# A change to a kernel

A Trainium2 kernel in raw Bass. Each change is traced through the code before it is run; then its result is given, and at the end why.

## The inputs

From the reference program:

~~~python
D_MODEL = 1024
BATCH = 1
SEQ = 512
DEPTH = 2
N_HEADS = 16
N_KV_HEADS = 2
HEAD_DIM = 64
GROUP = N_HEADS // N_KV_HEADS
ROT_DIM = HEAD_DIM // 4
ROPE_THETA = 500000.0
WINDOW = 128
BLOCK = 128
CONV_CH = D_MODEL // 2
CONV_WIDTH = 31
D_FF = -(-(8 * D_MODEL) // (3 * 256)) * 256
EPS = 1e-6
Q_W = N_HEADS * HEAD_DIM
KV_W = N_KV_HEADS * HEAD_DIM
IN_W = Q_W + 2 * KV_W + 2 * CONV_CH + 2 * D_MODEL
SPLITS = tuple(int(s) for s in np.cumsum([Q_W, KV_W, KV_W, CONV_CH, CONV_CH, D_MODEL])[:])
DEPTH_2 = 1
CHUNK = 128
RET_HEADS = 4
RET_DK = 128
RET_DV = 256
RET_QK_W = RET_HEADS * RET_DK
RET_V_W = RET_HEADS * RET_DV
SGU_GROUPS = 4
SGU_W = 1024
SGU_GW = SGU_W // SGU_GROUPS
D_FF_2 = 2816
CONV_W = 3
ROPE_BASE = 10000.0
IN_SPLITS = (RET_QK_W, RET_QK_W, RET_V_W, RET_V_W, SGU_W, SGU_W, D_MODEL, D_MODEL)
IN_W_2 = sum(IN_SPLITS)
_drawn_inputs = setup_inputs
def setup_inputs(seed=0):
    out = dict(first_inputs(seed))
    for name, value in second_inputs(seed + 1).items():
        if name != "x":
            out[name + "_2"] = value
    return out
def setup_inputs(seed=0):
    import zlib
    import numpy as np
    out = dict(_drawn_inputs(seed))
    spreads = {}
    factors = {'norm_mix': 3.009,
     'q_norm': 8.0,
     'k_norm': 8.0,
     'sinks': 18.089,
     'conv_ln_g': 3.41,
     'conv_ln_b': 3.681,
     'sgu_ln_b_2': 20.338,
     'b_spatial_2': 19.359,
     'conv_b_2': 4.06,
     'sgu_ln_g_2': 5.611,
     'g_post_mix_2': 3.79,
     'g_pre_ffn_2': 3.029,
     'g_post_ffn_2': 4.334}
    for name, (base, spread) in spreads.items():
        noise = np.random.default_rng([zlib.crc32(name.encode()), seed]).standard_normal(out[name].shape)
        drawn = base * np.exp(spread * noise) if base else spread * noise
        out[name] = __import__('jax').numpy.asarray(drawn.astype(out[name].dtype))
    for name, factor in factors.items():
        out[name] = (out[name] * factor).astype(out[name].dtype)
    return out
~~~

## The kernel

This version passes the check below. Parts that the changes do not touch are left out, as marked.

~~~python
from contextlib import ExitStack, contextmanager
import concourse.bass as bass
from concourse import mybir
import numpy as np
ALU = mybir.AluOpType
ACT = mybir.ActivationFunctionType
F32 = mybir.dt.float32
F32R = mybir.dt.float32r
P = 128
D = 1024
T = 512
KT = D // P
TB = T // P
DEPTH = 2
HEADS, KV_HEADS, HD = 16, 2, 64
QT = HEADS * HD // P
CONV_CH, TAPS = 512, 31
CT = CONV_CH // P
# ... lines 19 to 21 left out
EPS = 1e-6
# ... lines 23 to 26 left out
CH = 2048
# ... lines 28 to 37 left out
L_UG, L_KV, L_QG, L_GB, L_CO, L_OUT, L_GU, L_DOWN = 4, 2, 8, 4, 2, 4, 22, 16
L_CHUNKS = L_UG + L_KV + L_QG + L_GB + L_CO + L_OUT + L_GU + L_DOWN
S_SV, S_U, S_SGU, S_RET, S_AR, S_RO, S_OUT, S_UP, S_DOWN = 4, 4, 8, 12, 4, 4, 4, 22, 11
# ... lines 41 to 48 stand in the diff
B_N = B_CV + 8 * FT
class Loops:
# ... lines 51 to 54 left out
    def count(self, sem):
        if sem.name not in self.counts:
            self.counts[sem.name] = Count(self.eng, sem)
        return self.counts[sem.name]
    @contextmanager
    def loop(self, start, end):
        key = (self.name, self.n_loops)
        self.n_loops += 1
        strides = self.strides.setdefault(key, {})
        with self.eng.Fori(start, end) as i:
            outer = {k: (c.base, c.n) for k, c in self.counts.items()}
            for k, c in self.counts.items():
                if strides.get(k, 0):
                    c.base, c.n = self.eng.snap(c.base + c.n + (i - start) * strides[k]), 0
            before = {k: c.n for k, c in self.counts.items()}
            yield i
            for k, c in self.counts.items():
                strides[k] = c.n - before.get(k, 0)
        for k, c in self.counts.items():
            base, n = outer.get(k, (0, 0))
            c.base, c.n = base, n + (end - start) * strides[k]
class Count:
    def __init__(self, eng, sem):
        self.eng, self.sem, self.base, self.n = eng, sem, 0, 0
    def up(self, by=1):
        self.n += by
        return by
    def skip(self, by=1):
        self.n += by
    def next(self, by=1):
        self.n += by
        return self.base + self.n
    def now(self, back=0):
        return self.base + (self.n - back)
def program(nc, W, X, CONST, PARL, PARS, ROPE1, ROPE2, SGT, DIST, GOUT, OUT, strides):
    with ExitStack() as ctx:
        def sb(name, shape, dt=F32):
            return ctx.enter_context(nc.sbuf_tensor(name, shape, dt))
        raw = sb("w_raw", [P, 2, CH])
        whi = sb("w_hi", [P, 2, CH], F32R)
# ... lines 95 to 103 stand in the diff
        tB = sb("tB", [P, T + 2])
        tC = sb("tC", [P, T])
        tD = sb("tD", [P, T])
# ... lines 107 to 111 left out
        rt = sb("rstd_col", [P, TB])
        mv = sb("mean_var", [P, TB, 2])
        sm = sb("small", [P, 6, 8])
# ... lines 115 to 126 stand in the diff
        acth, actl = phase(("act_hi", [P, FT, T], F32R), ("act_lo", [P, FT, T], F32R))
        (ga, y, apad, qr, _, kd, _, va, _, pr, pt, _, rope1) = phase(
# ... lines 129 to 159 left out
        def psum(name, shape):
            return ctx.enter_context(nc.psum_tensor(name, shape, F32))
        mm = [psum("mm0", [P, T]), psum("mm1", [P, T])]
        sp = [psum("sp0", [P, 4, 256]), psum("sp1", [P, 4, 256])]
        spf = [t[:, :, :].rearrange("p a b -> p (a b)") for t in sp]
        ob = psum("ob", [P, T])
        mi = psum("misc", [P, T])
        def sem(name):
            return ctx.enter_context(nc.semaphore(name))
# ... lines 169 to 173 left out
        s_cst = sem("constants_loaded")
        s_par = sem("params_loaded")
# ... lines 176 to 178 left out
        s_whi = sem("w_hi_ready")
        s_w = sem("w_ready")
        s_mm = sem("tile_ready")
        s_half = sem("half_done")
        s_mmf = sem("tile_taken")
        s_ms = sem("misc_ready")
        s_msf = sem("misc_taken")
        s_fn = sem("scalar_value")
        s_val = sem("vector_value")
        s_in = sem("in_ready")
        s_sub = sem("operand_ready")
        s_rot = sem("vector_to_pe")
        s_sqq = sem("head_squares")
        s_sq = sem("square_ready")
        s_sum = sem("square_added")
        s_sqv = sem("square_for_vector")
        s_zs = sem("sum_zeroed")
        s_zero = sem("padding_zeroed")
        s_q = sem("q_ready")
        s_kv = sem("kv_ready")
        s_s = sem("scores_ready")
# ... lines 200 to 204 left out
        s_kt = sem("k_turned")
# ... lines 206 to 213 left out
        s_r2 = sem("root_squared")
        s_po = sem("pool_own")
        s_pt = sem("pt_ready")
        s_pc = sem("turned_probs_copied")
        s_o = sem("o_ready")
        s_of = sem("o_taken")
        s_ga = sem("gate_ready")
        s_ao = sem("scalar_own")
        s_do = sem("vector_own")
        s_gel = sem("gelu_ready")
# ... lines 224 to 228 left out
        s_out = sem("stored")
        s_free = sem("squares_used")
# ... lines 231 to 236 stand in the diff
            return og[:, 2 * hd + b // 2, b % 2 * DV:b % 2 * DV + DV]
        kv_rows = [slice(kv * HD, (kv + 1) * HD) for kv in range(2)]
        TH = T // 2
        gout = sq[:, :, :].rearrange("p a t -> p (a t)")
        up_banks = [(mm[0][:], mm[1][:]), (spf[0][:, 0:T], spf[0][:, T:2 * T])]
        four = (*up_banks[0], *up_banks[1])
# ... lines 243 to 251 stand in the diff
            if isinstance(m, int):
                return t[:, m, lo:hi]
            return t[:, bass.ds(m, 1), lo:hi].rearrange("p a t -> p (a t)")
        def col(t, c):
            return t[:, c:c + 1] if isinstance(c, int) else t[:, bass.ds(c, 1)]
        def r32(ap):
            return ap.bitcast(F32)
        block = ctx.enter_context(nc.Block())
        @block.sync
        def _(e):
            L = Loops(e, "sp", strides)
            w_free, raw_q, k_in, k_turned = (L.count(s) for s in (s_w, s_qr, s_kr, s_kt))
# ... lines 264 to 269 left out
            def load(n, slot, cols=CH):
                e.wait_ge(s_w, w_free.next())
                e.dma_start(raw[:, slot, 0:cols],
                            W[bass.ds(n, 1), :, 0:cols].rearrange("a p c -> (a p) c")).then_inc(s_raw[slot], 16)
            def stage(n0, pairs, cols=(CH, CH)):
                with L.loop(0, pairs) as i:
                    for c in range(2):
                        load(n0 + i * 2 + c, c, cols[c])
# ... lines 278 to 292 left out
            e.dma_start(cst[:], CONST[:]).then_inc(s_cst, 16)
            with L.loop(0, DEPTH) as l:
                n = e.snap(l * L_CHUNKS)
                w_free.skip(1)
                e.wait_ge(s_in, l * (2 * KT) + KT)
# ... lines 298 to 303 stand in the diff
                load(n + 6, 0)
                load(n + 7, 1)
# ... lines 306 to 308 left out
                e.wait_ge(s_kt, k_turned.next())
# ... lines 310 to 321 left out
            n = DEPTH * L_CHUNKS
            w_free.skip(1)
            e.wait_ge(s_mmf, DEPTH * L_MM + 2)
# ... lines 325 to 331 stand in the diff
            e.wait_ge(s_mmf, DEPTH * L_MM + 8 + 8 + 8 + 16 + 2)
            e.dma_start(rope2[:], ROPE2[:]).then_inc(s_tab2, 16)
# ... lines 334 to 350 left out
            for j in range(2 * TB):
                b, cs = j // 2, slice(j % 2 * T, j % 2 * T + T)
# ... lines 353 to 356 left out
        def _(e):
            L = Loops(e, "pool", strides)
            sq_in, added, zeroed = L.count(s_sq), L.count(s_sum), L.count(s_zs)
            zero, own = L.count(s_zero), L.count(s_po)
            guess, scale = L.count(s_qx), L.count(s_qn)
            e.sem_inc(s_sum, 2)
# ... lines 363 to 373 stand in the diff
                e.tensor_tensor(t, r, r, ALU.mult).then_inc(s_po, own.up())
                e.wait_ge(s_po, own.now())
                e.tensor_tensor(t, t, mean, ALU.mult).then_inc(s_po, own.up())
                e.wait_ge(s_po, own.now())
                L.park(s_idle)
                e.tensor_scalar(t, t, -0.5, 1.5, ALU.mult, ALU.add).then_inc(s_po, own.up())
# ... lines 380 to 385 stand in the diff
                e.wait_ge(s_mmf, l * L_MM + 2)
                L.park(s_idle)
# ... lines 388 to 393 left out
        def _(e):
            L = Loops(e, "act", strides)
            whi_out, tiles, half, taken = L.count(s_whi), L.count(s_mm), L.count(s_half), L.count(s_mmf)
            raws = [L.count(s_raw[0]), L.count(s_raw[1])]
# ... lines 398 to 404 stand in the diff
            tiles.skip(1)
            taken.skip(2)
            misc_taken.skip(1)
            def prep(slot, cols=CH, after_half=False):
                e.wait_ge(s_raw[slot], raws[slot].next(16))
                if after_half:
                    e.wait_ge(s_half, half.next())
                else:
                    e.wait_ge(s_mm, tiles.now())
                e.activation(whi[:, slot, 0:cols], raw[:, slot, 0:cols], ACT.Copy).then_inc(s_whi, whi_out.up())
# ... lines 415 to 422 left out
            def inverse_root(src, dst, signal=None):
                e.activation(src, src, ACT.Ln).then_inc(s_ao, own.up())
                e.wait_ge(s_ao, own.now())
                told = signal or fn
                e.activation(dst, src, ACT.Exp, scale=-0.5).then_inc(told.sem, told.up())
            def hi(dst, src, scale=1.0):
# ... lines 429 to 434 stand in the diff
                e.wait_ge(s_ao, own.now())
                e.activation(kr, ks, ACT.Exp, scale=-0.5).then_inc(s_ao, own.up())
                e.wait_ge(s_ao, own.now())
                e.activation(ks, kr, ACT.Square).then_inc(s_r2, r2.up())
# ... lines 439 to 443 left out
            def exps(s, h):
# ... lines 445 to 448 left out
                for n in range(TB):
# ... lines 450 to 452 left out
                    last = e.activation(p, p, ACT.Exp, bias=ng[:, j:j + 1], accum_out=ls[:, j:j + 1])
                last.then_inc(s_e, ex.up())
            def normalise(h):
                e.wait_ge(s_rl, dens.next())
                for n in range(TB):
                    p = pr[:, h, n, (P if n == 0 else 0):256]
                    last = e.activation(p, p, ACT.Copy, scale=rl[:, 4 * h + n:4 * h + n + 1])
# ... lines 460 to 467 left out
            def scale_guess():
                e.wait_ge(s_hm, means.next())
                e.activation(qs[:, 1, :], qs[:, 0, :], ACT.Ln).then_inc(s_ao, own.up())
                e.wait_ge(s_ao, own.now())
                e.activation(qs[:, 1, :], qs[:, 1, :], ACT.Exp, scale=-0.5).then_inc(s_qx, guess.up())
            def first_hi(ks):
                for k in ks:
                    hi(xh[:, k, :], x[:, k, :], pars[:, B_G0 + k:B_G0 + k + 1])
            def first_square(ks):
# ... lines 477 to 482 stand in the diff
            e.wait_ge(s_xk[0], 16)
            first_hi((1,))
# ... lines 485 to 496 left out
            e.wait_ge(s_rest, 16)
            prep_rest()
# ... lines 499 to 504 stand in the diff
                e.activation(rstd[:], ems, ACT.Ln).then_inc(s_ao, own.up())
                e.wait_ge(s_ao, own.now())
                e.activation(rstd[:], rstd[:], ACT.Exp, scale=-0.5).then_inc(s_fn, fn.up())
                up_gate(0, CH // 2)
                up_gate(1, CH // 2)
                tiles.skip(1)
# ... lines 511 to 517 stand in the diff
                taken.skip(1)
                prep(1)
                head_root()
                up_gate(0)
                e.wait_ge(s_kt, k_turned.next())
# ... lines 523 to 595 left out
                with L.loop(0, L_OUT // 2) as i:
                    for c in range(2):
                        for d in range(2):
# ... lines 599 to 601 left out
                                prep(c)
                            e.wait_ge(s_sum, added.next())
# ... lines 604 to 609 stand in the diff
                def gated(m, c, cols=CH):
                    tiles.skip(2)
                    prep(c, cols)
                    e.wait_ge(s_mmf, taken.next())
                    e.activation(tC[:], tA[:, 0:T], ACT.Silu).then_inc(s_fn, fn.up())
# ... lines 615 to 622 left out
                def down(m, d, cols=HALF):
# ... lines 624 to 628 left out
                    e.wait_ge(s_sum, added.next())
# ... lines 630 to 632 left out
                with L.loop(0, KT // 2 - 1) as i:
                    down(i * 2, 0)
# ... lines 635 to 647 stand in the diff
                        prep(1)
                    e.wait_ge(s_mmf, taken.next())
# ... lines 650 to 657 stand in the diff
                for d in range(2):
# ... lines 659 to 662 left out
                    e.activation(us[:, 2 * c + d, :], us[:, 2 * c + d, :], ACT.Gelu_apprx_tanh).then_inc(s_fn, fn.up())
# ... lines 664 to 690 left out
            def v_hi(hd, b):
                e.wait_ge(s_vc, centred.next())
                hi(rvh[:, b, :], values(hd, b))
            def head_squares():
# ... lines 695 to 700 stand in the diff
                inverse_root(sq[:, 0, :], sq[:, 1, :])
# ... lines 702 to 843 left out
        def _(e):
            L = Loops(e, "dve", strides)
            whi_in, w_out, tiles, taken = L.count(s_whi), L.count(s_w), L.count(s_mm), L.count(s_mmf)
            misc, misc_taken, fn, val = L.count(s_ms), L.count(s_msf), L.count(s_fn), L.count(s_val)
            in_out, sub, rot, own = L.count(s_in), L.count(s_sub), L.count(s_rot), L.count(s_do)
            zs, zero, qo, scores = (L.count(s) for s in (s_zs, s_zero, s_q, s_s))
            mxs, ex, probs = (L.count(s) for s in (s_m, s_e, s_p))
            r2, ogs, sqq = L.count(s_r2), L.count(s_og), L.count(s_sqq)
# ... lines 852 to 858 stand in the diff
            e.sem_inc(s_do, 1)
            w_out.skip(2)
# ... lines 861 to 864 left out
            TT, TS, STT = e.tensor_tensor, e.tensor_scalar, e.scalar_tensor_tensor
# ... lines 866 to 868 left out
            def prep(slot, cols=CH, first=0):
                e.wait_ge(s_whi, whi_in.next())
                TT(wlo[:, slot, first:cols], raw[:, slot, first:cols], r32(whi[:, slot, first:cols]),
                   ALU.subtract).then_inc(s_w, w_out.up())
            def prep_out(c):
                e.wait_ge(s_whi, whi_in.next())
# ... lines 875 to 881 stand in the diff
            def input_norm(dst, zero=True):
                mean_square(D, dst)
                if zero:
                    e.memset(ssum[:], 0.0).then_inc(s_zs, zs.up())
                e.wait_ge(s_fn, fn.next())
            def lo(dst, src, hi_, out=None):
                e.wait_ge(s_fn, fn.next())
                told = out or sub
                TT(dst, src, r32(hi_), ALU.subtract).then_inc(told.sem, told.up())
# ... lines 891 to 896 stand in the diff
            e.wait_ge(s_x0, 32)
# ... lines 898 to 900 left out
            def add_first(k, dst=ga[:, 0, :]):
                e.wait_ge(s_sq, k + 1)
# ... lines 903 to 916 left out
            for k in range(3, KT - 1):
# ... lines 918 to 924 stand in the diff
                more = TAPS - first
                taps += [tj for j in range(more) for tj in ((t, first + j), (t + 1, j))]
                first = more
# ... lines 928 to 940 left out
            with L.loop(0, DEPTH) as l:
                input_norm(ems, zero=False)
                at, tapped = [0], [0] * CT
# ... lines 944 to 977 left out
                def newton():
                    e.wait_ge(s_r2, r2.next())
                    e.wait_ge(s_msf, misc_taken.now())
                    step(TT(ks, ks, kt, ALU.mult))
                    step(TS(ks, ks, -0.5, 1.5, ALU.mult, ALU.add))
                    step(TT(kr, kr, ks, ALU.mult))
# ... lines 984 to 997 stand in the diff
                e.wait_ge(s_mm, tiles.next())
# ... lines 999 to 1004 stand in the diff
                step(STT(kt, ems, HD * EPS, mi[:], ALU.mult, ALU.add))
                TS(kt, kt, 1.0 / HD, None, ALU.mult).then_inc(s_msf, misc_taken.up())
# ... lines 1007 to 1025 left out
                convolve(TAPS_U[3][0])
                scores.skip(1)
# ... lines 1028 to 1034 stand in the diff
                        softmax_max(c - 1, 1)
                    if c > 1:
# ... lines 1037 to 1112 left out
                for m in range(KT + 1):
                    if m < KT:
# ... lines 1115 to 1120 left out
                        TT(merged[m % 2][:, 0:T], branch, ga[:, m, :], ALU.add).then_inc(s_val, val.up())
                    if m:
# ... lines 1123 to 1137 stand in the diff
                    take(tA[:, 0:T], 0)
                    take(tB[:, 0:T], 1)
                    prep(c, cols)
                    e.wait_ge(s_fn, fn.next())
# ... lines 1142 to 1149 left out
                def down(m, d, cols=HALF):
# ... lines 1151 to 1153 left out
                    else:
                        prep(0, cols)
# ... lines 1156 to 1175 stand in the diff
                    if b:
# ... lines 1177 to 1184 stand in the diff
            e.wait_ge(s_do, own.now())
            TS(mv[:, :, 1:2], mv[:, :, 1:2], EPS, None, ALU.add).then_inc(s_val, val.up())
            e.wait_ge(s_tab, 64)
            e.wait_ge(s_fn, fn.next())
# ... lines 1189 to 1269 left out
            for hd in range(RH):
# ... lines 1271 to 1307 left out
                e.wait_ge(s_fn, fn.next(2))
                for t in TABLES_DURING.get(hd, ()):
                    decay_table(t)
                e.wait_ge(s_o, o_in.next())
                e.tensor_copy(tC[:], ob[:]).then_inc(s_val, val.up())
# ... lines 1313 to 1319 stand in the diff
            take(ar[:, 1, :], 1)
            gate_output(RH - 1)
# ... lines 1322 to 1449 left out
            for b, pair in enumerate(rows):
                for d, bank in enumerate(pair):
                    cs = slice(d * T, d * T + T)
# ... lines 1453 to 1459 left out
                for d in range(2):
                    cs = slice(d * T, d * T + T)
                    STT(zr[:, b, cs], zr[:, b, cs], rt[:, b:b + 1], xr[:, b, cs],
                        ALU.mult, ALU.add).then_inc(s_fin, fin.up())
        @block.tensor
        def _(e):
# ... lines 1466 to 1479 stand in the diff
                MM(out, ah, bl, start=False, stop=False, **kw)
                return MM(out, al, bh, start=False, stop=last, **kw)
            def product(bank, slot, at, hi_, lo_, ks, ready=None, first=True, last=True):
                for j, k in enumerate(ks):
# ... lines 1484 to 1490 stand in the diff
                e.wait_ge(s_mmf, taken.next())
                product(bank, slot, at, hi_, lo_, range(n_k), ready).then_inc(s_mm, tiles.up())
            def small(lhs, rhs, src=None):
                if src is not None:
# ... lines 1495 to 1525 stand in the diff
                        e.wait_ge(s_w, w_in.next())
                        e.wait_ge(s_mmf, taken.next())
                        ins = product(d, 0, 0, acth, actl, range(FT // 2), None if d else ready, last=False)
                        ins.then_inc(s_half, half.up())
                        e.wait_ge(s_w, w_in.next())
# ... lines 1531 to 1563 left out
            def weigh(s):
                if s == QT - 1:
                    e.wait_ge(s_pc, copied.next(2))
                for j in range(TB):
                    n = 2 * P if j + 1 < TB else P
                    cs = slice(256 * j, 256 * j + n)
# ... lines 1570 to 1576 left out
            with L.loop(0, DEPTH) as l:
                first_pair()
                e.wait_ge(s_w, w_in.next())
# ... lines 1580 to 1586 stand in the diff
                e.wait_ge(s_w, w_in.next())
                out_tile(0, 1, 0, xh, xl, KT)
                e.wait_ge(s_kt, k_turned.next())
# ... lines 1590 to 1664 left out
                return ins
            e.wait_ge(s_mmf, taken.next(2))
# ... lines 1667 to 1680 stand in the diff
                ins = wide(0, b)
            ins.then_inc(s_half, half.up())
            e.wait_ge(s_w, w_in.next())
            for b in range(TB):
                wide(1, b).then_inc(s_mm, tiles.up())
# ... lines 1686 to 1701 left out
            def retain(hd):
                h = hd % 2
# ... lines 1704 to 1711 stand in the diff
                token_major(1 - h, 0, 2, free=v_taken)
                token_major(1 - h, 1, 3, free=v_taken)
                e.wait_ge(s_q, q_in.next(2))
                for mb in range(TB):
                    cs = slice(mb * P, (mb + 1) * P)
# ... lines 1717 to 1723 left out
                for d, dst in ((0, ob[:]), (1, spf[0][:, 0:T])):
                    for mb in range(TB):
                        cs = slice(d * P, (d + 1) * P)
                        ins = mm3(dst, rvh[:, mb, cs], rvl[:, mb, cs], rph[:, mb, :], rpl[:, mb, :],
                                  mb == 0, mb == TB - 1)
                    ins.then_inc(s_o, o_out.up())
            for hd in range(RH):
# ... lines 1731 to 1738 stand in the diff
            with L.loop(1, S_AR // 2):
# ... lines 1740 to 1754 left out
            first, second = halves
# ... lines 1756 to 1810 left out
            last = S_DOWN - 1
# ... lines 1812 to 1824 left out
            for b in range(2):
                for d in range(2):
                    rows_product(last, b, d).then_inc(s_mm, tiles.up())
            for b in range(2, TB):
                for d in range(2):
                    rows_product(last - 1, b, d)
                    rows_product(last, b, d).then_inc(s_mm, tiles.up())
# ... lines 1832 to 1840 stand in the diff
    return c
def rope_tables(theta, rot, width):
# ... lines 1843 to 1862 left out
def kernel(**inputs):
# ... lines 1864 to 1867 left out
    at = [0]
# ... lines 1869 to 1892 left out
    parl = np.zeros((DEPTH, P, A_N), np.float32)
# ... lines 1894 to 1912 left out
        all_tiles(a["w_out"][l])
# ... lines 1914 to 1964 left out
    for _ in range(2):
        nc = bacc.Bacc("TRN2", target_bir_lowering=False, num_devices=1)
        args = [nc.dram_tensor(f"in_{n}_dram", v.shape, F32, kind="ExternalInput").ap() for n, v in arrays.items()]
        args.append(nc.dram_tensor("out_0_dram", (P, TB, D), F32, kind="ExternalOutput").ap())
# ... lines 1969 to 1972 left out
~~~

## The check

Each version is built for the chip and then run in the instruction-level simulator with its race detector on. The run must end, and the outputs must be finite and agree with the reference within bounds. A version can fail by a data race, a semaphore race, a deadlock, NaN or inf, wrong values, a read of memory that it has not written, or a refusal by the build. The simulator fills memory that was never written with NaN and refuses most reads of bytes that still belong to an earlier tile.

## Change 1, to the kernel above

~~~diff
--- before.py
+++ after.py
@@ -41,8 +41,8 @@
 L_MM = 102
 S_CHUNKS = S_SV + S_U + S_SGU + S_RET + S_AR + S_RO + S_OUT + S_UP + S_DOWN
 N_CHUNKS = DEPTH * L_CHUNKS + S_CHUNKS
-C_ID, C_ONE, C_BD, C_MASK = 0, 128, 256, 384
-C_N = 1152
+C_ID, C_MASK = 0, 128
+C_N = 384
 A_QN, A_KN, A_SINK, A_CW, A_CB, A_LG, A_LB, A_GF, A_GN = 0, 1, 2, 18, 142, 146, 150, 154, 162
 A_N = 170
 B_GP, B_GF, B_GO, B_DL, B_G0, B_CV = 0, 8, 16, 24, 32, 40
@@ -95,9 +95,18 @@
         wlo = sb("w_lo", [P, 2, CH], F32R)
         x = sb("x", [P, KT, T])
         cst = sb("cst", [P, C_N])
+        onr = sb("ones", [P, 2, P], F32R)
+        sumh = sb("sum_hi", [P, T], F32R)
         parl = sb("parl", [P, A_N])
         pars = sb("pars", [P, B_N])
         rstd = sb("rstd", [P, T])
+        def phase(*tensors):
+            made = []
+            with ExitStack() as inner:
+                for name, shape, dt in tensors:
+                    made.append(inner.enter_context(nc.sbuf_tensor(name, shape, dt)))
+            return made
+        ssr, sqr = phase(("sum_lo", [P, T], F32R), ("square_lo", [P, 2, T], F32R))
         ssum = sb("ssum", [P, T])
         sq = sb("sq", [P, 2, T])
         tA = sb("tA", [P, T + 2])
@@ -115,12 +124,6 @@
         lg = sb("log_gamma", [P, 8])
         qs = sb("q_scale", [P, 3, 8])
         sb("to_512_bytes", [P, 92])
-        def phase(*tensors):
-            made = []
-            with ExitStack() as inner:
-                for name, shape, dt in tensors:
-                    made.append(inner.enter_context(nc.sbuf_tensor(name, shape, dt)))
-            return made
         zr, xr = phase(("z_rows", [P, TB, D], F32), ("x_rows", [P, TB, D], F32))
         xh = sb("in_hi", [P, KT, T], F32R)
         xl = sb("in_lo", [P, KT, T], F32R)
@@ -231,6 +234,8 @@
         s_gout = sem("output_scale_loaded")
         s_xt = sem("x_row_bank_ready")
         s_xe = sem("x_row_bank_taken")
+        s_rs = sem("rstd_ready")
+        s_one = sem("ones_ready")
         rstd_c = sq[:, 1, :]
         swapped1 = sq[:, 1, :]
         def values(hd, b):
@@ -243,9 +248,8 @@
         rows = [(spf[1][:, 0:T], spf[1][:, T:2 * T]), (ob[:], mi[:]), *up_banks]
         halves = (slice(0, TH), slice(TH, T))
         ident = cst[:, C_ID:C_ID + P]
-        ones = cst[:, C_ONE:C_ONE + P]
-        bd = cst[:, C_BD:C_BD + P]
-        two = cst[:, C_BD:C_BD + P:HD]
+        ones = onr[:, 0, :].bitcast(F32)
+        two = onr[:, 1, 0:P:HD].bitcast(F32)
         ems, kt, kr, ks = (ga[:, k, :] for k in range(4, KT))
         LEAD = TAPS - 1
         def tile(t, m, lo=0, hi=T):
@@ -298,6 +302,7 @@
                 e.dma_start(parl[:], PARL[bass.ds(l, 1)].rearrange("a p c -> (a p) c")).then_inc(s_par, 16)
                 e.dma_start(rope1[:], ROPE1[:]).then_inc(s_par, 16)
                 load(n + 2, 0, CH // 2)
+                w_free.skip(1)
                 load(n + 3, 1, CH // 2)
                 load(n + 4, 0)
                 load(n + 5, 1)
@@ -325,7 +330,10 @@
             sg = SGT[:, 2 * D:].rearrange("p (a g q) -> p a g q", a=2, g=SGU_G)
             for t, src in ((gtab, SGT[:, 0:D]), (btab, SGT[:, D:2 * D]), (bsp, sg[:, 0]), (wspr, sg[:, 1])):
                 e.dma_start(t[:], src).then_inc(s_tab, 16)
-            stage(n + 2, (S_SV + S_U + S_SGU) // 2 - 1)
+            load(n + 2, 0)
+            w_free.skip(1)
+            load(n + 3, 1)
+            stage(n + 4, (S_SV + S_U + S_SGU) // 2 - 2)
             n += S_SV + S_U + S_SGU
             load(n, 0)
             load(n + 1, 1)
@@ -363,11 +371,13 @@
             added.skip(2)
             def add_squares():
                 e.wait_ge(s_zs, zeroed.next())
-                for k in range(KT):
+                for k in range(KT - 1):
                     e.wait_ge(s_sq, sq_in.next())
                     if k:
                         e.wait_ge(s_sum, added.now())
                     e.tensor_tensor(ssum[:], ssum[:], sq[:, k % 2, :], ALU.add).then_inc(s_sum, added.up())
+                sq_in.skip(1)
+                added.skip(1)
             def q_scale():
                 mean, r, t = (qs[:, j, :] for j in range(3))
                 e.wait_ge(s_qx, guess.next())
@@ -380,6 +390,12 @@
                 e.wait_ge(s_po, own.now())
                 e.tensor_tensor(r, r, t, ALU.mult).then_inc(s_qn, scale.up())
             e.memset(tD[:], 0.0).then_inc(s_po, own.up())
+            e.memset(tC[:, 0:P], 1.0).then_inc(s_po, own.up())
+            e.memset(tC[:, P:2 * P], 0.0).then_inc(s_po, own.up())
+            e.wait_ge(s_po, own.now())
+            for kv, r in enumerate(kv_rows):
+                e.memset(tC[r, P + kv * HD:P + kv * HD + HD], 1.0).then_inc(s_po, own.up())
+            e.wait_ge(s_po, own.now())
             sq_in.skip(KT)
             added.skip(KT)
             with L.loop(0, DEPTH) as l:
@@ -398,7 +414,7 @@
             misc_taken, fn, val, own = L.count(s_msf), L.count(s_fn), L.count(s_val), L.count(s_ao)
             sqq, sq_out, added = L.count(s_sqq), L.count(s_sq), L.count(s_sum)
             scores, mxs, ex, turned, copied, gate = (L.count(s) for s in (s_s, s_m, s_e, s_pt, s_pc, s_ga))
-            ofree, gel, par, r2 = L.count(s_of), L.count(s_gel), L.count(s_par), L.count(s_r2)
+            root, gel, par, r2 = L.count(s_rs), L.count(s_gel), L.count(s_par), L.count(s_r2)
             ogs, raw_q, means, guess, dens = (L.count(s) for s in (s_og, s_qr, s_hm, s_qx, s_rl))
             k_turned, kv_out = L.count(s_kt), L.count(s_kv)
             probs, sqv = L.count(s_p), L.count(s_sqv)
@@ -429,6 +445,9 @@
                 e.activation(dst, src, ACT.Copy, scale=scale).then_inc(s_fn, fn.up())
             def square(src, k):
                 e.activation(tile(sq, k), src, ACT.Square).then_inc(s_sq, sq_out.up())
+            def sum_hi():
+                e.wait_ge(s_sum, added.now(-2))
+                hi(sumh[:], ssum[:])
             def head_root():
                 e.wait_ge(s_msf, misc_taken.next())
                 e.activation(ks, kt, ACT.Ln).then_inc(s_ao, own.up())
@@ -477,6 +496,8 @@
                 for k in ks:
                     e.activation(ga[:, k, :], x[:, k, :], ACT.Square).then_inc(s_sq, sq_out.up())
             e.preload_act_table_set(LN_EXP)
+            e.wait_ge(s_po, 5)
+            e.activation(onr[:, :, :], tC[:, 0:2 * P].rearrange("p (a b) -> p a b", a=2), ACT.Copy).then_inc(s_one, 1)
             e.wait_ge(s_x0, 32)
             first_hi((0,))
             prep(0, CH // 4)
@@ -499,6 +520,7 @@
             first_square(range(4, KT))
             added.skip(KT)
             prep(1)
+            sum_hi()
             with L.loop(0, DEPTH) as l:
                 e.preload_act_table_set(LN_EXP)
                 e.wait_ge(s_msf, misc_taken.next())
@@ -511,7 +533,9 @@
                 prep(0)
                 e.wait_ge(s_mmf, taken.next())
                 e.activation(sq[:, 1, :], pr[:, 0, 0:2, :].rearrange("p a b -> p (a b)"),
-                             ACT.Square).then_inc(s_sqq, sqq.up())
+                             ACT.Square).then_inc(s_ao, own.up())
+                e.wait_ge(s_ao, own.now())
+                hi(sumh[:], sq[:, 1, :])
                 e.preload_act_table_set(LN_EXP)
                 e.wait_ge(s_par, par.next(32))
                 tiles.skip(1)
@@ -604,6 +628,7 @@
                             e.wait_ge(s_mmf, taken.next())
                             hi(tile(xh, m), tile(x, m), col(parl, m + A_GF))
                             square(tile(x, m), d)
+                sum_hi()
                 e.preload_act_table_set(LN_EXP)
                 e.wait_ge(s_msf, misc_taken.next())
                 inverse_root(tD[:], rstd[:])
@@ -635,13 +660,14 @@
                     down(i * 2 + 1, 1)
                 down(KT - 2, 0)
                 down(KT - 1, 1, CH)
+                sum_hi()
             e.preload_act_table_set(LN_EXP)
-            ofree.skip((QT + 1) * DEPTH)
-            e.wait_ge(s_of, ofree.next())
-            inverse_root(rt[:], rt[:])
             e.wait_ge(s_tab, 64)
             for i in range(2):
                 prep(0, after_half=True)
+                if i == 0:
+                    e.wait_ge(s_msf, misc_taken.next())
+                    inverse_root(tD[:], rstd[:], signal=root)
                 for b in range(TB):
                     tiles.skip(1)
                     if b == TB - 1:
@@ -650,8 +676,6 @@
                     s = sv[:, b, i * T:i * T + T]
                     e.activation(s, s, ACT.Gelu_apprx_tanh).then_inc(s_gel, gel.up())
             e.preload_act_table_set(LN_EXP)
-            e.wait_ge(s_msf, misc_taken.next())
-            inverse_root(tD[:], rstd[:], signal=own)
             e.wait_ge(s_val, val.next())
             inverse_root(mv[:, :, 1:2], mv[:, :, 1:2])
             for c in range(S_U):
@@ -695,6 +719,8 @@
                 for d in range(2):
                     e.wait_ge(s_val, val.next())
                     e.activation(sq[:, d, :], (tC, tD)[d][:], ACT.Square).then_inc(s_fn, fn.up())
+                e.wait_ge(s_val, val.next())
+                hi(sumh[:], sq[:, 0, :])
             def output_root():
                 e.preload_act_table_set(LN_EXP)
                 e.wait_ge(s_msf, misc_taken.next())
@@ -852,7 +878,9 @@
             raw_q, sums, means, scale, dens = (L.count(s) for s in (s_qr, s_hs, s_hm, s_qn, s_rl))
             o_in, o_taken, gate, gel, par = (L.count(s) for s in (s_o, s_of, s_ga, s_gel, s_par))
             fin, sqv, swaps, k_swaps, k_out = (L.count(s) for s in (s_fin, s_sqv, s_sw, s_sk, s_kr))
-            k_turned = L.count(s_kt)
+            k_turned, squares, added = L.count(s_kt), L.count(s_sq), L.count(s_sum)
+            squares.skip(KT)
+            added.skip(2 + KT)
             e.sem_inc(s_w, 2)
             e.sem_inc(s_mmf, 2)
             e.sem_inc(s_msf, 1)
@@ -875,7 +903,7 @@
                 TT(wo[:, c, 1, :], raw[:, c % 2, :], r32(wo[:, c, 0, :]), ALU.subtract).then_inc(s_w, w_out.up())
             def take(dst, bank, op_in=None):
                 e.wait_ge(s_mm, tiles.next())
-                TT(dst, mm[bank][:], rstd[:] if op_in is None else op_in, ALU.mult).then_inc(s_mmf, taken.up())
+                TT(dst, four[bank], rstd[:] if op_in is None else op_in, ALU.mult).then_inc(s_mmf, taken.up())
             def mean_square(n, dst):
                 e.wait_ge(s_ms, misc.next())
                 TS(dst, mi[:], 1.0 / n, EPS, ALU.mult, ALU.add).then_inc(s_msf, misc_taken.up())
@@ -891,6 +919,16 @@
             def in_lo(m, g):
                 e.wait_ge(s_fn, fn.next())
                 STT(tile(xl, m), tile(x, m), g, r32(tile(xh, m)), ALU.mult, ALU.subtract).then_inc(s_in, in_out.up())
+            def last_square():
+                e.wait_ge(s_sq, squares.next(KT))
+                e.wait_ge(s_sum, added.next(KT - 1))
+                TT(ssum[:], ssum[:], sq[:, (KT - 1) % 2, :], ALU.add).then_inc(s_sum, added.up())
+            def prep_and_sum():
+                e.wait_ge(s_whi, whi_in.next())
+                for cs in (slice(0, CH // 2), slice(CH // 2, CH)):
+                    TT(wlo[:, 1, cs], raw[:, 1, cs], r32(whi[:, 1, cs]), ALU.subtract).then_inc(s_w, w_out.up())
+                    if cs.start == 0:
+                        lo(ssr[:], ssum[:], sumh[:], rot)
             def first_lo(ks):
                 for k in ks:
                     in_lo(k, pars[:, B_G0 + k:B_G0 + k + 1])
@@ -918,7 +956,7 @@
                 add_first(k).then_inc(s_do, own.up())
             add_first(KT - 1, ssum[:]).then_inc(s_sum, 1)
             e.sem_inc(s_sum, KT - 1)
-            prep(1)
+            prep_and_sum()
             first = sum(TAPS_U[0])
             taps = [(0, j) for j in range(first)]
             for t in range(CT - 1):
@@ -984,14 +1022,14 @@
                 e.wait_ge(s_do, own.now())
                 take(tA[:, 0:T], 0)
                 take(tB[:, 0:T], 1)
-                e.wait_ge(s_o, o_in.next())
-                TS(rt[:], ob[:, 0:TB], HD * EPS / D, HD * EPS * EPS, ALU.mult, ALU.add).then_inc(s_of, o_taken.up())
                 prep(0, CH // 2)
                 up_gate(0)
                 convolve(TAPS_U[0][0])
-                take(tA[:, 0:T], 0)
+                take(tA[:, 0:T], 2)
+                e.wait_ge(s_o, o_in.next())
+                TS(rt[:], ob[:, 0:T:P], HD * EPS, None, ALU.mult).then_inc(s_of, o_taken.up())
                 convolve(TAPS_U[0][1])
-                take(tB[:, 0:T], 1)
+                take(tB[:, 0:T], 3)
                 prep(1, CH // 2)
                 up_gate(1)
                 convolve(TAPS_U[1][0])
@@ -999,6 +1037,7 @@
                 e.tensor_copy(kraw, mm[0][:]).then_inc(s_mmf, taken.up())
                 convolve(TAPS_KV[0])
                 prep(0)
+                lo(sqr[:, 1, :], sq[:, 1, :], sumh[:], rot)
                 convolve(TAPS_KV[1])
                 take(vval, 1)
                 e.wait_ge(s_ms, misc.next())
@@ -1028,7 +1067,7 @@
                 convolve(TAPS_U[3][1])
                 take(tB[:, 0:T], 1)
                 up_gate(3)
-                sqq.skip(1 + QT)
+                sqq.skip(QT)
                 for c in range(QT):
                     if c:
                         softmax_max(c - 1, 0)
@@ -1123,15 +1162,23 @@
                         lo(ml[:, m - 1, :], merged[(m - 1) % 2][:, 0:T], mh[:, m - 1, :])
                     if m in (0, 4, KT):
                         prep((1, 0, 1)[m // 4])
-                with L.loop(0, L_OUT // 2) as i:
+                def out(m, d):
+                    e.wait_ge(s_mm, tiles.next())
+                    TT(tile(x, m), mm[d][:], tile(x, m), ALU.add).then_inc(s_mmf, taken.up())
+                    in_lo(m, col(parl, m + A_GF))
+                with L.loop(0, L_OUT // 2 - 1) as i:
                     for c in range(2):
                         for d in range(2):
-                            m = i * 4 + (2 * c + d)
-                            e.wait_ge(s_mm, tiles.next())
-                            TT(tile(x, m), mm[d][:], tile(x, m), ALU.add).then_inc(s_mmf, taken.up())
-                            in_lo(m, col(parl, m + A_GF))
-                            if d:
-                                prep(c)
+                            out(i * 4 + (2 * c + d), d)
+                        prep(c)
+                out(KT - 4, 0)
+                out(KT - 3, 1)
+                prep(0)
+                out(KT - 2, 0)
+                out(KT - 1, 1)
+                last_square()
+                prep(1)
+                lo(ssr[:], ssum[:], sumh[:], rot)
                 input_norm(tD[:])
                 L.park(s_idle)
                 def gated(m, c, cols=CH):
@@ -1156,20 +1203,27 @@
                     e.wait_ge(s_mm, tiles.next())
                     TT(tile(x, m), mm[d][:], tile(x, m), ALU.add).then_inc(s_mmf, taken.up())
                     in_lo(m, col(parl, m + A_GN))
-                    prep(1, cols)
+                    if cols == CH:
+                        last_square()
+                        prep_and_sum()
+                    else:
+                        prep(1, cols)
                 with L.loop(0, KT // 2 - 1) as i:
                     down(i * 2, 0)
                     down(i * 2 + 1, 1)
                 down(KT - 2, 0)
                 down(KT - 1, 1, CH)
-            e.wait_ge(s_o, o_in.next())
-            TS(rt[:], ob[:, 0:TB], 1.0 / D, EPS, ALU.mult, ALU.add).then_inc(s_of, o_taken.up())
-            e.wait_ge(s_fn, fn.next())
+            mean_square(D, tD[:])
+            e.memset(ssum[:], 0.0).then_inc(s_do, own.up())
             def piece(b, i):
                 e.wait_ge(s_gel, gel.next())
                 e.bn_stats(st[:, b, i, :], sv[:, b, i * T:i * T + T]).then_inc(s_do, own.up())
             for i in range(2):
                 prep(0)
+                if i == 0:
+                    e.wait_ge(s_o, o_in.next())
+                    TS(rt[:], ob[:, 0:T:P], 1.0, None, ALU.mult).then_inc(s_of, o_taken.up())
+                    e.wait_ge(s_of, o_taken.now())
                 for b in range(TB):
                     e.wait_ge(s_mm, tiles.next())
                     TS(sv[:, b, i * T:i * T + T], four[b], rt[:, b:b + 1], None, ALU.mult).then_inc(s_mmf, taken.up())
@@ -1177,8 +1231,6 @@
                         piece(b - 1, i)
                 prep(1)
                 piece(TB - 1, i)
-            mean_square(D, tD[:])
-            e.memset(ssum[:], 0.0).then_inc(s_do, own.up())
             e.wait_ge(s_do, own.now())
             for c in range(TB):
                 e.bn_aggr(mv[:, c, :], st[:, c, :, :].rearrange("p a b -> p (a b)")).then_inc(s_do, own.up())
@@ -1313,7 +1365,8 @@
                 e.wait_ge(s_o, o_in.next())
                 e.tensor_copy(tD[:], spf[0][:, 0:T]).then_inc(s_val, val.up())
                 e.wait_ge(s_fn, fn.next(2))
-                TT(sq[:, 0, :], sq[:, 0, :], sq[:, 1, :], ALU.add).then_inc(s_rot, rot.up())
+                TT(sq[:, 0, :], sq[:, 0, :], sq[:, 1, :], ALU.add).then_inc(s_val, val.up())
+                lo(sqr[:, 0, :], sq[:, 0, :], sumh[:], rot)
             e.memset(ssum[:], 0.0).then_inc(s_do, own.up())
             take(ar[:, 0, :], 0)
             output_variance()
@@ -1466,14 +1519,13 @@
             L = Loops(e, "pe", strides)
             w_in, tiles, half, taken = L.count(s_w), L.count(s_mm), L.count(s_half), L.count(s_mmf)
             misc, misc_taken, inp, sub, rot = (L.count(s) for s in (s_ms, s_msf, s_in, s_sub, s_rot))
-            sqq, added, q_in, kv_in, scores = (L.count(s) for s in (s_sqq, s_sum, s_q, s_kv, s_s))
+            sqq, q_in, kv_in, scores = (L.count(s) for s in (s_sqq, s_q, s_kv, s_s))
             probs, turned, copied, o_out = (L.count(s) for s in (s_p, s_pt, s_pc, s_o))
             means = L.count(s_hm)
             sums, k_turned, k_doubled = (L.count(s) for s in (s_hs, s_kt, s_kd))
             e.sem_inc(s_mm, 1)
             w_in.skip(2)
             tiles.skip(1)
-            added.skip(2)
             MM = e.matmul
             def mm3(out, ah, al, bh, bl, first, last, **kw):
                 MM(out, ah, bh, start=first, stop=False, **kw)
@@ -1484,7 +1536,7 @@
                     if ready is not None:
                         e.wait_ge(ready.sem, ready.next())
                     a = slice((at + j) * P, (at + j + 1) * P)
-                    ins = mm3(mm[bank][:], whi[:, slot, a], wlo[:, slot, a], hi_[:, k, :], lo_[:, k, :],
+                    ins = mm3(four[bank], whi[:, slot, a], wlo[:, slot, a], hi_[:, k, :], lo_[:, k, :],
                               first and j == 0, last and j == len(ks) - 1)
                 return ins
             def out_tile(bank, slot, at, hi_, lo_, n_k, ready=None):
@@ -1495,31 +1547,42 @@
                     e.wait_ge(src.sem, src.next())
                 e.wait_ge(s_msf, misc_taken.next())
                 MM(mi[:], lhs, rhs, start=True, stop=True).then_inc(s_ms, misc.up())
-            def token_sums():
-                e.wait_ge(s_cst, 16)
-                e.wait_ge(s_sum, added.next(KT))
-                small(ones, ssum[:])
+            def sum_halves(j, low):
+                e.wait_ge(s_rot, rot.next())
+                e.wait_ge(s_msf, misc_taken.next())
+                MM(mi[:], onr[:, j, :], sumh[:], start=True, stop=False)
+                MM(mi[:], onr[:, j, :], low, start=False, stop=True).then_inc(s_ms, misc.up())
+            def tile_with_sum(bank, slot, at, n, low):
+                e.wait_ge(s_mmf, taken.next())
+                product(bank, slot, at, xh, xl, range(n), last=False)
+                sum_halves(0, low)
+                product(bank, slot, at + n, xh, xl, range(n, KT), first=False).then_inc(s_mm, tiles.up())
+            def by_tokens(src):
+                for b in range(TB):
+                    ins = e.transpose(ob[:, b * P:(b + 1) * P], src[:, b * P:(b + 1) * P], ident)
+                ins.then_inc(s_o, o_out.up())
             def first_pair():
-                e.wait_ge(s_w, w_in.next())
-                out_tile(0, 0, 0, xh, xl, KT, inp)
-                e.wait_ge(s_w, w_in.next())
-                e.wait_ge(s_mmf, taken.next())
-                product(1, 0, KT, xh, xl, range(KT // 2), last=False)
-                token_sums()
-                for b in range(TB):
-                    ins = MM(ob[:, b:b + 1], ssum[:, b * P:(b + 1) * P], ones[:, 0:1], start=True, stop=True)
-                ins.then_inc(s_o, o_out.up())
-                product(1, 0, KT + KT // 2, xh, xl, range(KT // 2, KT), first=False).then_inc(s_mm, tiles.up())
-                e.wait_ge(s_w, w_in.next())
                 for d in range(2):
-                    out_tile(d, 1, KT * d, xh, xl, KT)
+                    e.wait_ge(s_w, w_in.next())
+                    out_tile(d, 0, KT * d, xh, xl, KT, None if d else inp)
+                e.wait_ge(s_one, 1)
+                sum_halves(0, ssr[:])
+                for d in range(2):
+                    e.wait_ge(s_w, w_in.next())
+                    product(2 + d, 1, KT * d, xh, xl, range(KT)).then_inc(s_mm, tiles.up())
+                    if d == 0:
+                        e.wait_ge(s_cst, 16)
+                        e.wait_ge(s_msf, misc_taken.now(-1))
+                        by_tokens(ems)
+                taken.skip(2)
             def pair(hi_, lo_, ready=None, norm=False):
                 for c in range(2):
                     e.wait_ge(s_w, w_in.next())
                     for d in range(2):
-                        out_tile(d, c, KT * d, hi_, lo_, KT, ready if c == d == 0 else None)
-                        if norm and c == d == 0:
-                            token_sums()
+                        if norm and c == 0 and d == 1:
+                            tile_with_sum(1, 0, KT, 2, ssr[:])
+                        else:
+                            out_tile(d, c, KT * d, hi_, lo_, KT, ready if c == d == 0 else None)
             def down():
                 def two(ready):
                     for d in range(2):
@@ -1580,7 +1643,7 @@
                 out_tile(0, 0, 0, xh, xl, KT)
                 e.wait_ge(s_w, w_in.next())
                 out_tile(1, 1, 0, xh, xl, KT)
-                small(bd, sq[:, 1, :], sqq)
+                sum_halves(1, sqr[:, 1, :])
                 e.wait_ge(s_w, w_in.next())
                 out_tile(0, 0, 0, xh, xl, KT)
                 out_tile(1, 0, KT, xh, xl, KT)
@@ -1667,14 +1730,13 @@
             for b in range(TB):
                 ins = wide(0, b, None if b else inp, parts=b == 0)
             ins.then_inc(s_half, half.up())
-            e.wait_ge(s_sum, added.next(KT))
-            for b in range(TB):
-                ins = MM(ob[:, b:b + 1], ssum[:, b * P:(b + 1) * P], ones[:, 0:1], start=True, stop=True)
-            ins.then_inc(s_o, o_out.up())
-            small(ones, ssum[:])
-            e.wait_ge(s_w, w_in.next())
+            sum_halves(0, ssr[:])
+            e.wait_ge(s_w, w_in.next(2))
             for b in range(TB):
                 wide(1, b, None if b else inp).then_inc(s_mm, tiles.up())
+                if b == 1:
+                    e.wait_ge(s_rs, 1)
+                    by_tokens(rstd)
             e.wait_ge(s_w, w_in.next())
             for b in range(TB):
                 e.wait_ge(s_mmf, taken.next())
@@ -1704,8 +1766,9 @@
                 e.wait_ge(s_w, w_in.next())
                 out_tile(0, h, 0, xh, xl, KT)
                 if hd:
-                    small(ones, sq[:, 0, :], rot)
-                out_tile(1, h, KT, xh, xl, KT)
+                    tile_with_sum(1, h, KT, 3, sqr[:, 0, :])
+                else:
+                    out_tile(1, h, KT, xh, xl, KT)
                 e.wait_ge(s_w, w_in.next())
                 token_major(1 - h, 0, 0)
                 token_major(1 - h, 1, 1)
@@ -1731,8 +1794,7 @@
                 retain(hd)
             e.wait_ge(s_w, w_in.next())
             out_tile(0, 0, 0, xh, xl, KT)
-            small(ones, sq[:, 0, :], rot)
-            out_tile(1, 0, KT, xh, xl, KT)
+            tile_with_sum(1, 0, KT, 3, sqr[:, 0, :])
             e.wait_ge(s_w, w_in.next())
             out_tile(0, 1, 0, xh, xl, KT)
             out_tile(1, 1, KT, xh, xl, KT)
@@ -1832,9 +1894,7 @@
 def constants():
     c = np.zeros((P, C_N), np.float32)
     c[:, C_ID:C_ID + P] = np.eye(P)
-    c[:, C_ONE:C_ONE + P] = 1.0
     i = np.arange(P)
-    c[:, C_BD:C_BD + P] = i[:, None] // HD == i[None, :] // HD
     j = np.arange(256)
     rel = i[:, None] + P - j[None, :]
     c[:, C_MASK:C_MASK + 256] = np.where((rel >= 0) & (rel < P), 0.0, -2.0 ** 100)
~~~

### Trace

1. Hunks in order.
- Constants: `C_N` goes from 1152 to 384; the ones and block-diagonal tables leave `cst`.
- SBUF: `onr` and `sumh` are added. `phase` moves up, and `ssr` and `sqr` are made before `ssum` and `sq`.
- Semaphores `s_rs` and `s_one` are added. `ones` and `two` become views of `onr`.
- SP: one more `w_free.skip(1)` in each layer and one in the tail; `stage` starts at n+4.
- Pool: seven adds per norm, and `tC` is filled with the ones patterns.
- ACT: `sum_hi`, the `onr` copy, a split of the k squares, and the final root moved up.
- DVE: `last_square`, `prep_and_sum`, takes from banks 2 and 3, the last trip of the out loop unrolled, `rt` from `ob[:, 0:T:P]`.
- PE: `sum_halves`, `tile_with_sum`, `by_tokens`, a new `first_pair`.

2. Space. `cst` loses 768·4 = 3072 bytes. `onr` adds 2·128·4 = 1024 and `sumh` adds 2048. The permanent total is unchanged. `phase` frees 2048 + 4096 bytes, which `ssum` (2048) and `sq` (4096) then take at the same addresses. So `ssr` is `ssum`, `sqr` is `sq`, and each `lo` is an in-place subtract.

3. Who writes `onr`? Pool issues `tD` (1), `tC` ones (2), `tC` zeros (3), a wait at 3, then two blocks (4, 5). ACT waits `s_po, 5`, copies into an F32R tensor and raises `s_one`. PE waits `s_one, 1` before its first `sum_halves`. Column group kv has ones on rows kv·64 to kv·64+63, which equals the old block-diagonal. Every later reader on PE follows that wait. DVE meets `tC` again only after `s_ms`, which follows `s_one`.

4. `s_sum` by number. Pool gives 2, then DVE gives 1 + 7, so 10 is the full total. ACT's counter is 8 after `added.skip(KT)`, and `now(-2)` is 10: all increments are needed. First norm in the loop: ACT waits 9, 10, 11 up to 16 for the slots. Pool makes 11 to 17. DVE waits `s_sq` ≥ 16 and `s_sum` ≥ 17, adds slot 1 and makes 18. ACT's `sum_hi` waits 16 + 2 = 18. Pool skips one in each counter, so its next group starts at 18 and also waits `s_zs`. The next norm repeats with 8 more. The two incrementing engines are ordered at every waited value.

5. Do the `s_fn` orders match? In the out part ACT issues `hi(xh 7)`, the square, then `sum_hi`. DVE consumes one in `in_lo`, then `last_square`, `prep(1)`, and `lo(ssr)` takes the next; `input_norm` takes the root's. In `down` the order is the same, with `lo` between two halves of `wlo`. In the k part ACT raises fn after both first up-gates; DVE's `lo(sqr[:, 1, :])` stands after `up_gate(1)` and `prep(0)`. In the retention part two squares precede `hi(sumh)`, and DVE takes `fn.next(2)` and then one.

6. Same-engine read-after-write on DVE: `TT(sq0)` raises `s_val`; ACT's `hi` waits for it, and `lo` waits for that `hi`. In `last_square` the chain runs through `s_sum` and `sum_hi`. The k square on ACT has `e.wait_ge(s_ao, own.now())` before `hi`. All three are fenced by a semaphore.

7. Is `sumh` overwritten while PE reads it? `sum_halves` raises `s_ms`, DVE raises `s_msf`, and ACT waits `misc_taken.next` for the root before it reaches the next `hi(sumh)`. The k use is followed by `head_root`, which waits likewise. `ssum` is cleared only after `mean_square`, so the low half is read by then.

8. Weight counts. `prep_and_sum` raises `s_w` twice for slot 1. PE's `first_pair` waits twice on slot 0, as it did before the change, and now twice on slot 1; the tail uses `w_in.next(2)`. SP skips one and waits for the second half before `load(n + 3, 1)`. In the tail, n+2 and n+3 plus six pairs from n+4 end at n+15, which is 16 chunks. `s_whi` still moves once for the slot-1 chunk of `prep_and_sum`.

9. `first_pair` banks. Tiles 1 and 2 go to `mm0` and `mm1`, tiles 3 and 4 to the two banks of `sp0` with no `s_mmf` wait. In layer 0 these are unused. In layer 1 the earlier readers are the softmax and ACT's copy of the turned probs, whose results feed all of the output and down tiles that DVE has since taken. `taken.skip(2)` makes tile 5 wait for 5, which is three takes, so `mm0` is free. `take(…, 2)` and `take(…, 3)` read the matching banks through `four`. The middle lines before the first scores are left out; q and kv readiness come from DVE work after take 4.

10. `by_tokens(ems)`. After `sum_halves` took n, `now(-1)` is n+1, which only the new `TS` into `ems` gives. The four fp32 transposes write disjoint columns of `ob`; the Trainium skill's PSUM page says several transposes may share a bank because nothing accumulates. `ob[:, 0:T:P]` gives 4 columns, one per token block. HD·EPS·ems equals the old HD·EPS/D·sum + HD·EPS². In the tail the transposed tensor is `rstd`, times 1.0, the old inverse root.

11. Could the tail deadlock? PE does four half tiles, raises `s_half`, then the sum, and waits `s_rs` after b = 1. DVE does `mean_square` first. ACT does `prep(0, after_half=True)`, waits `s_msf`, then makes the root with `signal=root`. SP's load of n+2 needs `s_w` of slot 0 and stands behind SP's wait for the layers' takes on `s_mmf`. DVE's wait on `s_o` comes after its own prep. No edge points back at PE's later tiles. The removed fn wait on DVE matches the removed ACT root; `s_of` no longer has an ACT waiter.

12. `tile_with_sum`: the first product has stop off, the second has `first=False` and starts at column `at + n`, so k runs 0 to 7 once. The interleaved sum uses `mi`, another bank, so its start flag clears no bits of bank 1. Its `taken.next()` needs only the preceding bank-1 take, which DVE did before `last_square` or the variance. Rot increments and waits pair one for one in the printed order.

13. `sqq` falls by one on ACT and PE, and DVE skips `QT`. Loop counts: the out loop has one trip, and integers pass through `tile` and `col`. Unseen uses of `bd` or of PE's `added` cannot be judged.

14. No fault was found. The riskiest new access is PE's unguarded write to `sp0` in `first_pair`, covered by the previous layer's chain into `e.wait_ge(s_w, w_in.next())`. Next is the in-place `ssr` over `ssum`, covered by `sum_hi` and the `s_fn` wait in `lo`. The forecast is that the version should pass, with the remaining doubt in omitted lines.

Verdict before the run: it passes the check (chance of passing: 80 in 100).

### Result

The version passed the check. It also gave the right result on a Trainium2 chip.

## Why change 1 passed

A near version failed with a data race:

~~~text
RaceCondition: Serialization hazard (Pool instruction with Q7 core 0 writing SBUF partitions 64-79 then Pool instruction with Q7 core 4 writing SBUF partitions 64-79): the earlier instruction is Pool instruction #9 and engine Pool is only synchronized with Pool instructions through #7 when the current instruction issues; two Q7 cores both reading, or both writing, the same 16 SBUF partitions at the same time can corrupt data and hang the Pool engine (seen on trn2 hardware). Make the Pool engine wait for the earlier instruction's completion before it issues the current one.
Earlier instruction:
[cut]
~~~

From that version to this one:

~~~diff
--- before.py
+++ after.py
@@ -396,4 +396,5 @@
             for kv, r in enumerate(kv_rows):
                 e.memset(tC[r, P + kv * HD:P + kv * HD + HD], 1.0).then_inc(s_po, own.up())
+            e.wait_ge(s_po, own.now())
             sq_in.skip(KT)
             added.skip(KT)
~~~

The easiest place to break is Pool's start-up fill of `tC`. Inside `for kv, r in enumerate(kv_rows)`, the second `e.memset(tC[r, P + kv * HD:P + kv * HD + HD], 1.0)` starts at partition 64. A Pool instruction's Q7 cores are counted from the operand's start partition, so core 0 writes partitions 64-79. In a 128-partition instruction starting at 0, core 4 writes them.

The near version lacks the `e.wait_ge(s_po, own.now())` after that loop. Its message gives Pool instruction #9, core 0, against a later one, core 4, both writing partitions 64-79, with Pool synchronised only through #7. That fits the earlier wait, which covers the three full memsets: #7 is then the zero fill, and #8 and #9 the two blocks. Different bytes do not help; the message's rule concerns two cores on the same 16 partitions.

ACT's `e.wait_ge(s_po, 5)` protects the `onr` copy and holds back nothing that Pool issues without an ACT signal. The later instruction is cut from the message; likely it comes with `L.park(s_idle)` or the left-out loop lines. In this version the added wait holds Pool until both blocks have completed. The rule comes from the message; the GPSIMD page says that consecutive Pool instructions are no barrier between cores.

The trace in hindsight. The forecast was right. Its closing of memory and counter risks held: step 3 gave the `s_po` values, step 4 the `s_sum` totals 10 and 18, step 9 the `sp0` banks. But it never asked what orders the partition-64 memset against Pool's next instruction; step 3 stopped at `s_po` 4 and 5, and step 6 took up same-engine order on DVE and ACT only. Steps 3 and 9 leaned partly on left-out lines, for other uses of `tC` and the first scores, and step 13 left unseen uses of `bd` and PE's `added` open. The build and run settle those names and orders for this version.

To carry over. When a change adds a Pool instruction whose operand starts off partition 0, map its Q7 cores from that start and check that a completion wait or an explicit drain stands before the next Pool instruction that reaches the same 16 partitions through another core, both reading or both writing, even where the bytes differ.
